# A change to a kernel

A Trainium2 kernel in raw Bass. Each change is traced through the code before it is run; then its result is given, and at the end why.

## The inputs

From the reference program:

~~~python
D_MODEL = 1024
BATCH = 1
SEQ = 256
DEPTH = 2
N_MEM = 256
EPS = 1e-6
MOBA_HEADS = 8
MOBA_HEAD_DIM = 64
MOBA_BLOCK = 256
MOBA_TOPK = 3
MOBA_Q_CHUNK = 64
A_WIDTH = MOBA_HEADS * MOBA_HEAD_DIM
POOL_WINDOWS = (2, 4, 8, 16)
POOL_GROUP = 128
POOL_WIDTH = POOL_GROUP * len(POOL_WINDOWS)
EV_IN = 3 * A_WIDTH + POOL_WIDTH
EV_MIX = A_WIDTH + POOL_WIDTH
SGU_GROUPS = 4
SGU_GROUP = 128
SGU_CHUNK = 128
SGU_WIDTH = SGU_GROUPS * SGU_GROUP
DN_HEADS = 4
DN_HEAD_DIM = 128
DN_WIDTH = DN_HEADS * DN_HEAD_DIM
DN_CONV = 4
DN_CHUNK = 64
OD_SPLITS = [2 * SGU_WIDTH, 2 * SGU_WIDTH + 3 * DN_WIDTH,
             2 * SGU_WIDTH + 4 * DN_WIDTH, 2 * SGU_WIDTH + 4 * DN_WIDTH + DN_HEADS]
OD_IN = 2 * SGU_WIDTH + 4 * DN_WIDTH + 2 * DN_HEADS
OD_MIX = SGU_WIDTH + DN_WIDTH
XATTN_HEADS = 4
XATTN_HEAD_DIM = D_MODEL // XATTN_HEADS
D_FF = 256 * ((8 * D_MODEL // 3 + 255) // 256)
FFN_CONV = 3
N_EVEN = (DEPTH + 1) // 2
N_ODD = DEPTH // 2
RET_HEADS = 4
RET_DK = 256
NSA_HD = 64
def setup_inputs(seed=0):
    out = dict(first_inputs(seed))
    for name, value in second_inputs(seed + 1).items():
        if name != "x":
            out[name + "_2"] = value
    return out
def setup_inputs(seed=0):
    import zlib
    import numpy as np
    out = dict(_drawn_inputs(seed))
    spreads = {}
    factors = {'mem_norm': 8.0,
     'norm_xattn': 8.0,
     'sgu_ln_g': 8.0,
     'sgu_ln_b': 8.0,
     'sgu_b': 6.03,
     'dn_norm_g': 6.533,
     'norm_mix_g_2': 5.153,
     'cmp_pos_k_2': 8.0,
     'cmp_pos_v_2': 8.0,
     'norm_ffn_g_2': 5.214,
     'norm_final_g_2': 5.466}
    for name, (base, spread) in spreads.items():
        noise = np.random.default_rng([zlib.crc32(name.encode()), seed]).standard_normal(out[name].shape)
        drawn = base * np.exp(spread * noise) if base else spread * noise
        out[name] = __import__('jax').numpy.asarray(drawn.astype(out[name].dtype))
    for name, factor in factors.items():
        out[name] = (out[name] * factor).astype(out[name].dtype)
    return out
~~~

## The kernel

This version passes the check below. Parts that the changes do not touch are left out, as marked.

~~~python
from contextlib import ExitStack
import math
import numpy as np
import concourse.bass as bass
from concourse import mybir
F32 = mybir.dt.float32
F32R = mybir.dt.float32r
ALU = mybir.AluOpType
ACT = mybir.ActivationFunctionType
AX = mybir.AxisListType
P = 128
SEQ = 256
# ... lines 13 to 22 left out
DN_HEADS, DN_CHUNK, DN_CONV = 4, 64, 4
D_FF = 2816
FF_UNITS = D_FF // 256
FF_TILES = D_FF // P
# ... lines 27 to 49 left out
    at, table = 0, {}
# ... lines 51 to 54 left out
def constants():
# ... lines 56 to 64 left out
    for h in range(RET_HEADS):
        lg = math.log(1.0 - 2.0 ** (-5.0 - h))
        for lo, hi, k0, q0 in ((0, 256, 0, 0), (256, 384, 128, 128)):
            diff = (q0 + np.arange(hi - lo))[None, :] - (k0 + i)[:, None]
            dec[:, h, lo:hi] = np.where(diff >= 0, np.exp(np.maximum(diff, 0) * lg), 0.0) / 16.0
    c["decay"] = dec.reshape(P, -1)
    pool = np.zeros((P, 4, TT, SEQ), np.float64)
    for g, w in enumerate(POOL_WINDOWS):
# ... lines 73 to 79 left out
    end = np.arange(N_CMP) * CMP_STRIDE + CMP_LEN - 1
    c["fold"] = np.tile(np.eye(32), (4, 1))
    c["cmpmask"] = np.stack([(t * P + i)[:, None] >= end[None, :] for t in range(TT)], 1).reshape(P, -1)
    dist = np.arange(512) - 256
# ... lines 84 to 87 left out
    oh[bucket, np.arange(512)] = 1.0
    c["bucket"] = oh
    c["bucket_rev"] = oh[:, ::-1]
    same = (i[:, None] // DN_CHUNK) == (i[None, :] // DN_CHUNK)
    c["cum"] = same & (i[:, None] <= i[None, :])
    c["total"] = same
    c["chunk0"] = np.broadcast_to((i[:, None] < DN_CHUNK), (P, P))
    c["chunk1"] = np.broadcast_to((i[:, None] >= DN_CHUNK), (P, P))
    c["ones"] = np.ones((P, P))
# ... lines 97 to 106 stand in the diff
        table[name] = (at, a.shape[1])
        parts.append(a)
        at += a.shape[1]
    return table, np.ascontiguousarray(np.concatenate(parts, 1))
ROW_LOADS, CONST_LOADS, PARAMS = 15, 16, 3
WARM = 10
BIAS_LOADS = 12
CONST, CONST_DATA = constants()
# ... lines 115 to 118 left out
class Banks:
    def __init__(self, full, empty):
        self.full, self.empty = full, empty
        self.used = [0] * len(full)
        self.uses = {}
    def take(self, pe, key, b):
        n = self.used[b]
        assert key not in self.uses, key
        self.uses[key] = (b, n)
        self.used[b] += 1
        if n:
            pe.wait_ge(self.empty[b], n)
    def wait_full(self, eng, key):
        b, n = self.uses[key]
        eng.wait_ge(self.full[b], n + 1)
    def wait_emptied(self, eng, key):
        b, n = self.uses[key]
        eng.wait_ge(self.empty[b], n + 1)
class Steps:
    def __init__(self, sem, names):
        self.sem, self.names, self.marked = sem, names, 0
    def mark(self, name):
        assert self.names[self.marked % len(self.names)] == name, (name, self.names[self.marked % len(self.names)])
        self.marked += 1
        return self.sem, 1
    def after(self, name, i=0):
        return self.sem, i * len(self.names) + self.names.index(name) + 1
def build(nc, I, consts, out):
    ctx = ExitStack()
    with ctx:
# ... lines 149 to 162 left out
        ident = sb("ident", [P, P])
# ... lines 164 to 166 left out
        sums = sb("sums", [P, 6, 2])
# ... lines 168 to 177 left out
        nothing = sb("nothing", [P, P + PIECE], F32R)
# ... lines 179 to 181 left out
        small = sb("small", [P, 24, 8])
# ... lines 183 to 191 left out
        def at(off, *shape):
            n = int(np.prod(shape))
            v = region[:, off:off + n]
            if len(shape) == 2:
                v = v.rearrange("p (a b) -> p a b", a=shape[0])
            if len(shape) == 3:
                v = v.rearrange("p (a b c) -> p a b c", a=shape[0], b=shape[1])
            return v, off + n
# ... lines 200 to 202 left out
        c_total, o = at(o, P)
        c_chunk0, o = at(o, P)
        c_chunk1, o = at(o, P)
        c_ones, o = at(o, P)
# ... lines 207 to 213 stand in the diff
        e_v, o = at(o, TT, 512)
        e_p, o = at(o, TT, 512)
        i_rows, _ = at(o, N_ROWS_PAD // P, P)
        e_pooled, o = at(o, 4, SEQ)
# ... lines 218 to 235 left out
        d_kb, o = at(o, 8, P)
        d_vb, o = at(o, 8, P)
        d_kd, o = at(o, 8, P)
        d_A, o = at(o, 8, P)
        d_QK, o = at(o, 8, P)
        d_B, o = at(o, 8, P)
        d_U, o = at(o, 8, P)
# ... lines 243 to 249 stand in the diff
        c_decay, o = at(o, RET_HEADS, 384)
        c_cos, o = at(o, SEQ)
        c_sin, o = at(o, SEQ)
        c_cmp, o = at(o, TT, N_CMP)
# ... lines 254 to 293 left out
        d_wT, d_u = d_B, d_T
# ... lines 295 to 300 left out
        bank = [ctx.enter_context(nc.psum_tensor(f"bank{b}", [P, 512], F32)) for b in range(8)]
        full = [sem(f"bank_full{b}") for b in range(8)]
        empty = [sem(f"bank_empty{b}") for b in range(8)]
# ... lines 304 to 324 left out
        const_loads = sem("const_loads")
# ... lines 326 to 536 left out
        B = Banks(full, empty)
# ... lines 538 to 540 left out
        DV = Steps(dn_dve, ["scaled0", "conv0", "scaled1", "conv1", "shifted", "squares", "g", "scaled2", "conv2", "logs", "diag_a", "diag_b",
                            "shift_a", "shift_b", "vn", "A", "T00", "T01", "QK", "o0", "d_out0", "o1", "d_out1"])
        DP = Steps(dn_pool, [f"B{v}{t}" for v in range(2) for t in range(TT)] + ["gate", "zero_vn"]
# ... lines 544 to 589 left out
        def _(pe):
            mm, tr = nc.tensor.matmul, nc.tensor.transpose
# ... lines 592 to 861 left out
            tr(bank[3][:, 0:EARLY_ROWS], i_rows[0:EARLY_ROWS, 0, :], ident[0:EARLY_ROWS, 0:EARLY_ROWS]).then_inc(full[3], 1)
# ... lines 863 to 932 left out
            def pooled():
                for t in range(TT):
                    B.wait_emptied(pe, ("ep", "t", t))
                pe.wait_ge(const_loads, CONST_LOADS * 16)
# ... lines 937 to 968 left out
            def square_sums():
                pe.wait_ge(*DV.after("squares"))
# ... lines 971 to 975 left out
            def turn_sums():
# ... lines 977 to 981 left out
                pe.wait_ge(*DV.after("g"))
# ... lines 983 to 986 left out
            def decay_rows(n, src, step):
                pe.wait_ge(*DV.after(step))
# ... lines 989 to 995 left out
            def rows_b():
                decay_rows("rowb", d_T, "diag_b")
# ... lines 998 to 1013 left out
            for g in range(SGU_G):
                m = tr(bank[5][:, g * P:(g + 1) * P], d_ws[:, g, :], ident[:, :])
# ... lines 1016 to 1025 left out
            def turn_dmix(k0, banks):
                for k, b in zip((k0, k0 + 1), banks):
                    B.take(pe, ("dmixT", k), b)
                    for t in range(TT):
                        if k == 0:
# ... lines 1031 to 1041 stand in the diff
            for t in range(TT):
                B.take(pe, ("sgu", t), 6 + t)
                for g in range(SGU_G):
                    m = mm(bank[6 + t][:, g * P:(g + 1) * P], d_wsT[:, g, :], d_zv[:, t, g * P:(g + 1) * P], start=True, stop=True)
                m.then_inc(full[6 + t], 1)
            for v in range(1, 6):
                for t in range(TT):
# ... lines 1049 to 1057 stand in the diff
                    if v > 1:
                        B.wait_emptied(pe, ("Y", v - 1, t))
# ... lines 1060 to 1075 stand in the diff
            def values_and_keys(t):
                B.wait_emptied(pe, ("YT", 5, t))
                b = (6, 0)[t]
# ... lines 1079 to 1091 stand in the diff
            B.wait_emptied(pe, ("u", 0))
            for name, b, left in (("kv", 7, d_kd), ("o2", 6, d_QK)):
                B.take(pe, (name, 0), b)
                for a in range(4):
                    m = mm(bank[b][:, a * P:(a + 1) * P], left[0:DN_CHUNK, a, :], d_u[0:DN_CHUNK, a, :], start=True, stop=True)
                m.then_inc(full[b], 1)
            values_and_keys(1)
            for c in range(1, 4):
                t, e = c // 2, c % 2
                B.wait_emptied(pe, ("kv", c - 1))
                B.wait_emptied(pe, ("wT", t))
                B.take(pe, ("ws", c), 4)
                for a in range(4):
                    m = mm(bank[4][:, a * P:(a + 1) * P], d_wT[:, 4 * t + a, :], d_state[:, a, :], start=True, stop=True)
                m.then_inc(full[4], 1)
                B.take(pe, ("o1", c), 5)
                for a in range(4):
                    m = mm(bank[5][:, a * P:(a + 1) * P], d_cv[:, a, t * P:(t + 1) * P], d_state[:, a, :], start=True, stop=True)
                m.then_inc(full[5], 1)
# ... lines 1111 to 1120 left out
            def turn_d_out():
                for t in range(TT):
                    pe.wait_ge(*DV.after(f"d_out{t}"))
                    for k in range(4, 8):
                        if t == 0:
                            B.take(pe, ("dmixT", k), k)
                        m = tr(bank[k][:, t * P:(t + 1) * P], xs[:, t, k * P:(k + 1) * P], ident[:, :])
# ... lines 1128 to 1133 left out
            for i in range(2):
# ... lines 1135 to 1254 left out
                def turn_mix(n):
                    for t in range(TT):
                        B.wait_emptied(pe, (f"{L}onsa{n}", "t", t))
                    for k in range(4 * n, 4 * n + 4):
                        b = 4 + k % 4
                        B.take(pe, ("mixT2", L, k), b)
                        for t in range(TT):
                            m = tr(bank[b][:, t * P:(t + 1) * P], xs[:, t, k * P:(k + 1) * P], ident[:, :])
# ... lines 1263 to 1269 left out
        def _(sp):
            sp.dma_start(ident[:, :], consts[:, CONST["ident"][0]:CONST["ident"][0] + P]).then_inc(ident_loaded, 16)
            x_src = I["x"][0].rearrange("(t p) n -> p t n", p=P)
            sp.dma_start(h[:, :, 0:512], x_src[:, :, 0:512]).then_inc(x_loads, 16)
            sp.dma_start(first_weights, first_source).then_inc(first_quarter, 16)
            def half_free(name, j):
                if name in SPLIT:
                    sp.wait_ge(w_lo_ready, first_piece[name] + last_piece_of(name, j) + 1)
                else:
                    sp.wait_ge(unit_read, whole_number[name] + 1)
            def short(name):
                return name in BY_ROWS and pieces(name) != PIECES
            def load_table():
                for j, name in enumerate(("bucket", "bucket_rev")):
                    c = CONST[name][0]
                    sp.dma_start(onehot[j][0:BUCKETS + 1, :], consts[0:BUCKETS + 1, c:c + 512]).then_inc(table_loads, 16)
                sp.dma_start(rel[0:BUCKETS, :], I["rel_bias_2"]).then_inc(table_loads, 16)
            def load_constants():
                for dst, name in ((c_pool.rearrange("p a b c -> p (a b c)"), "pool"), (c_causal, "causal"), (c_cum, "cum"),
                                  (c_total, "total"), (c_chunk0, "chunk0"), (c_chunk1, "chunk1"), (c_ones, "ones"),
                                  (c_dmask, "dmask"), (c_dmask_t, "dmask_t"), (c_upper, "upper")):
# ... lines 1291 to 1297 stand in the diff
                sp.dma_start(dn_row[:, 1, :], I["dn_a_log"].broadcast_to([P, 4])).then_inc(const_loads, 16)
                sp.dma_start(dn_g[:, :], I["dn_norm_g"].broadcast_to([P, P])).then_inc(const_loads, 16)
                assert CONST_LOADS == 16
            for n, (name, halves) in enumerate(units):
                if n == RING:
                    sp.dma_start(i_mem, I["mem"][0].rearrange("(t p) n -> p t n", p=P)).then_inc(mem_loads, 16)
                if n == RING + 1:
                    load_constants()
                for j, loads in enumerate(halves):
                    if n == 0 and j == 1:
                        sp.dma_start(h[:, :, 512:D], x_src[:, :, 512:D]).then_inc(x_second, 16)
# ... lines 1309 to 1315 left out
                    for dst, src in loads:
                        sp.dma_start(dst(n % RING), src).then_inc(landed[n % RING][j], 16)
            for t in range(TT):
                sp.wait_ge(h_done, t + 1)
                sp.dma_start(out[0][t * P:(t + 1) * P, 512:D], xs[:, t, 512:D]).then_inc(stored, 16)
            sp.wait_ge(stored, 64)
        @block.gpsimd
        def _(pool):
# ... lines 1324 to 1339 left out
            def remainders(*names, first=0, end=None):
                for name in names:
                    for p in range(first, end or pieces(name)):
                        pool.wait_ge(w_hi_ready, first_piece[name] + (p + 1))
                        src, view = piece_of(name, index[name] % RING, p)
                        tt(view(w_lo), src, view(w_hi), ALU.subtract).then_inc(w_lo_ready, 1)
# ... lines 1346 to 1357 left out
            for q in range(2):
                m = tt(mem_lo[:, 4 * q:4 * q + 4, :], memT[:, 4 * q:4 * q + 4, :], mem_hi[:, 4 * q:4 * q + 4, :], ALU.subtract)
# ... lines 1360 to 1373 left out
            ts(mv[:, 0:2, 1], mv[:, 0:2, 1], EPS, None, ALU.add)
            pool.drain()
            tt(mv[:, 0:2, 1], mv[:, 0:2, 1], half[:, 0:2], ALU.pow).then_inc(*sgu_pool.mark("rstd"))
            remainders("odg", first=HELD - 1)
# ... lines 1378 to 1389 stand in the diff
                        v_ = d_gate[:, t, :].rearrange("p (a b) -> p a b", a=4)
                        m = tt(v_, v_, dn_g[:, :].rearrange("p (o n) -> p o n", o=1).broadcast_to([P, 4, P]), ALU.mult)
                    m.then_inc(*DP.mark("gate"))
                    B.wait_full(pool, ("vN", 1))
                    nc.gpsimd.memset(d_vn.rearrange("p e n -> p (e n)"), 0.0).then_inc(*DP.mark("zero_vn"))
            remainders("1mix0", end=HELD)
            for t in range(TT):
                pool.wait_ge(*DA.after(f"osq{t}"))
                w = np.s_[:, 22, 4 * t:4 * t + 4]
                ts(small[w], small[w], 1.0 / P, EPS, ALU.mult, ALU.add)
                pool.drain()
                tt(small[w], small[w], half[:, 0:4], ALU.pow).then_inc(*DP.mark(f"orstd{t}"))
# ... lines 1402 to 1406 left out
            for i in range(2):
# ... lines 1408 to 1418 left out
                for a, following in enumerate((f"{L}gr1", f"{L}gr2", f"{L}gr3", f"{L}ma0")):
# ... lines 1420 to 1432 left out
        def _(act):
            A = nc.scalar.activation
            def copy(o, i_, **kw):
                return A(o, i_, ACT.Copy, **kw)
            def round_weights(name, first=0, end=None, read=None):
# ... lines 1438 to 1441 left out
                for p in range(first, end or pieces(name)):
# ... lines 1443 to 1453 left out
                    copy(view(w_hi), src).then_inc(w_hi_ready, 1)
# ... lines 1455 to 1460 left out
            def high_x(key, ks):
                z, g = NORMS.index(key), gains(key)
                for k in ks:
                    half_key, src = turned_bank(key, k)
                    B.wait_full(act, half_key)
                    copy(x_hi[:, k, :], src, scale=g(k)).then_inc(x_hi_ready, 1)
            def high_mix(L, ks):
                for k in ks:
                    B.wait_full(act, ("mixT2", L, k))
                    copy(x_hi[:, k, :], bank[4 + k % 4][:, 0:SEQ]).then_inc(mixed_hi_ready, 1)
# ... lines 1471 to 1492 left out
            def probabilities(pair):
                for par in range(2):
                    B.wait_full(act, (pair.key, "T", par))
                    copy(turned[:, pair.pt0 + par, :], bank[6 * par][:, 0:384]).then_inc(empty[6 * par], 1)
# ... lines 1497 to 1512 left out
            def probabilities_cross(hd):
                B.wait_full(act, (hd.key, "T"))
                b = B.uses[(hd.key, "T")][0]
                copy(turned_cross[:, hd.at % 2, :], bank[b][:, :]).then_inc(empty[b], 1)
            def evacuate(key, dst, **kw):
                b = B.uses[key][0]
                B.wait_full(act, key)
                n = int(np.prod(dst.shape[1:]))
                src = bank[b][:, 0:n]
                if len(dst.shape) == 3:
                    src = src.rearrange("p (a b) -> p a b", a=dst.shape[1])
                f = kw.pop("func", ACT.Copy)
                A(dst, src, f, **kw).then_inc(empty[b], 1)
# ... lines 1526 to 1553 left out
            copy(xs_table, bank[4][0:NSA_HEADS, 0:3 * P]).then_inc(empty[4], 1)
            B.wait_emptied(act, "table")
            act.dma_start(scratch.rearrange("q a x -> a q x"),
                          xs_table.unsqueeze(1).broadcast_to([NSA_HEADS, P, 3 * P])).then_inc(table_saved, 16)
# ... lines 1558 to 1579 left out
            def ffn_conv(L):
                first_unit(f"{L}up0", f"{L}f")
                r0 = ROWS["ffn_conv"][0] + L * 3 * 2 * FF_TILES + 2 * 2 * FF_TILES
                def last_tap(j, q):
# ... lines 1584 to 1589 left out
                    for c in range(2):
                        row = r0 + q * FF_TILES + 2 * j + c
# ... lines 1592 to 1617 left out
            def load_block2(part):
                if part == 0:
                    act.dma_start(gain_row, I["final_norm"].rearrange("(o n) -> o n", o=1).broadcast_to([P, D])).then_inc(gain_loads, 16)
                    for dst, name in ((c_cos, "cos"), (c_sin, "sin"), (c_decay.rearrange("p a b -> p (a b)"), "decay"),
                                      (c_cmp.rearrange("p a b -> p (a b)"), "cmpmask"), (c_fold, "fold")):
                        c, w = CONST[name]
                        act.dma_start(dst, consts[:, c:c + w]).then_inc(block2_loads, 16)
# ... lines 1625 to 1633 left out
            act.dma_start(d_lng, I["sgu_ln_g"].broadcast_to([P, 512])).then_inc(params_loaded, 16)
            act.dma_start(d_lnb, I["sgu_ln_b"].broadcast_to([P, 512])).then_inc(params_loaded, 16)
            r_conv = ROWS["dn_conv"][0] + (DN_CONV - 1) * 12
            def last_tap(j):
                act.wait_ge(*DV.after(f"scaled{j}"))
# ... lines 1639 to 1641 left out
                m.then_inc(*DA.mark(f"tap{j}"))
            def silu(j):
                act.wait_ge(*DV.after(f"conv{j}"))
                v = d_cv[:, 4 * j:4 * j + 4, :]
                A(v, v, ACT.Silu).then_inc(*DA.mark(f"silu{j}"))
# ... lines 1647 to 1659 left out
            m.then_inc(*DA.mark("beta"))
# ... lines 1661 to 1663 left out
            act.wait_ge(*DV.after("shifted"))
            A(small[:, 1, :], small[:, 0, :], ACT.Abs).then_inc(*DA.mark("abs"))
# ... lines 1666 to 1670 left out
            A(small[:, 3, :], small[:, 2, :], ACT.Ln, bias=1.0).then_inc(*DA.mark("softplus"))
# ... lines 1672 to 1676 left out
            copy(small[:, 6:8, :].rearrange("p a b -> p (a b)"), bank[5][:, 0:16])
# ... lines 1678 to 1681 left out
            A(small[:, 10:12, :].rearrange("p a b -> p (a b)"), small[:, 20:22, :].rearrange("p a b -> p (a b)"),
              ACT.Ln).then_inc(*DA.mark("rates"))
            act.wait_ge(*DV.after("logs"))
            A(small[:, 16:19, :].rearrange("p a b -> p (a b)"), small[:, 16:19, :].rearrange("p a b -> p (a b)"),
              ACT.Exp).then_inc(*DA.mark("factors"))
# ... lines 1687 to 1692 left out
            act.wait_ge(*DV.after("shift_a"))
            for c in range(8):
                m = A(d_A[:, c, :], d_A[:, c, :], ACT.Exp, bias=small[:, 14, c:c + 1], scale=-1.0)
            m.then_inc(*DA.mark("decay_a"))
            round_weights("odg", HELD - 1, HELD)
            act.wait_ge(*DV.after("shift_b"))
            for c in range(8):
                m = A(d_QK[:, c, :], d_QK[:, c, :], ACT.Exp, bias=small[:, 15, c:c + 1])
            m.then_inc(*DA.mark("decay_b"))
            round_weights("odg", HELD)
            gelu("zu", d_zu)
            for t in range(TT):
                evacuate(("odg", "t", t), d_gate[:, t, :], func=ACT.Silu, scale=rstd[:, t:t + 1])
            def high_dmix(ks):
                for k in ks:
                    B.wait_full(act, ("dmixT", k))
                    b = B.uses[("dmixT", k)][0]
# ... lines 1710 to 1716 stand in the diff
                evacuate(("u", t), d_u[:, 4 * t:4 * t + 4, :])
                evacuate(("wT", t), d_wT[:, 4 * t:4 * t + 4, :])
            round_weights("1mix0", 0, HELD, read=("odg", "t", 1))
            for t in range(TT):
                act.wait_ge(*DV.after(f"o{t}"))
                for a in range(4):
                    m = A(d_A[:, 4 * t + a, :], xs[:, t, 512 + a * P:512 + (a + 1) * P], ACT.Square, accum_out=small[:, 22, 4 * t + a:4 * t + a + 1])
                m.then_inc(*DA.mark(f"osq{t}"))
            round_weights("1mix0", HELD, HELD + 1)
            high_dmix(range(4, 8))
# ... lines 1727 to 1730 left out
            for i in range(2):
# ... lines 1732 to 1736 left out
                for a in range(RET_HEADS):
                    round_weights(f"{L}vr{a + 1}" if a < 3 else f"{L}gr0")
                    for t in range(TT):
                        evacuate((f"{L}vr{a}", "t", t), r_v[:, a, t, :], scale=rstd[:, t:t + 1])
                def retention_high(a):
                    for t in range(TT):
                        B.wait_full(act, ("rT", L, a, t))
                        copy(rt_hi[:, 4 * a:4 * a + 4, t * P:(t + 1) * P],
                             bank[4 + t][:, :].rearrange("p (a b) -> p a b", a=4)).then_inc(rt_hi_ready, 1)
                for a, following in enumerate((f"{L}gr1", f"{L}gr2", f"{L}gr3", f"{L}ma0")):
                    round_weights(following, 0, HELD - 1)
                    for t in range(TT):
                        evacuate((f"{L}gr{a}", "t", t), r_g[:, t, a * RET_DV:(a + 1) * RET_DV], func=ACT.Silu, scale=rstd[:, t:t + 1])
# ... lines 1750 to 1774 left out
                def hidden_copy(j):
                    B.wait_full(act, ("hid", L, j))
                    copy(n_hid[j], bank[6][:, 0:256]).then_inc(empty[6], 1)
# ... lines 1778 to 1803 left out
                A(n_pc[:, :, :, 0:N_CMP].rearrange("p t a n -> p (t a) n"), n_pc[:, :, :, 0:N_CMP].rearrange("p t a n -> p (t a) n"),
                  ACT.Exp).then_inc(*NA.mark("exp"))
# ... lines 1806 to 1823 left out
                m.then_inc(*NA.mark("gate"))
# ... lines 1825 to 1842 left out
                if i:
                    B.wait_full(act, (f"3up{FF_UNITS - 1}", 3))
                    act.dma_start(gain_row, I["norm_final_g_2"].rearrange("(o n) -> o n", o=1).broadcast_to([P, D])).then_inc(gain_loads, 16)
# ... lines 1846 to 1853 left out
            for t in range(TT):
                copy(xs[:, t, 0:512], xs[:, t, 0:512], scale=rstd[:, t:t + 1]).then_inc(out_done, 1)
# ... lines 1856 to 1859 left out
        def _(dve):
            tt, ts, stt = nc.vector.tensor_tensor, nc.vector.tensor_scalar, nc.vector.scalar_tensor_tensor
# ... lines 1862 to 1866 left out
            def mean_square(src, dst):
# ... lines 1868 to 1876 left out
                stt(dst, h_mv[:, :, 1], EPS, dst, ALU.add, ALU.add).then_inc(ms_ready, 1)
# ... lines 1878 to 1883 left out
            def low_x(key, ks):
                z, g = NORMS.index(key), gains(key)
                for k in ks:
                    half_key, src = turned_bank(key, k)
                    dve.wait_ge(x_hi_ready, KT * z + k + 1)
                    stt(x_lo[:, k, :], src, g(k), x_hi[:, k, :], ALU.mult, ALU.subtract).then_inc(empty[4 + k % 4], 1)
# ... lines 1890 to 1905 left out
            def evacuate_split(key, where):
# ... lines 1907 to 1912 left out
                tt(lo, src, hi, ALU.subtract).then_inc(empty[b], 1)
# ... lines 1914 to 1921 left out
            def evacuate_turned(*name, i=0):
                for t in range(TT):
                    for q in range(2):
# ... lines 1925 to 1927 left out
                        tt(x_lo[v], bank[4 + 2 * t + q][:, :].rearrange("p (a b) -> p a b", a=4), x_hi[v],
                           ALU.subtract).then_inc(empty[4 + 2 * t + q], 1)
            def finish():
# ... lines 1931 to 1955 left out
                for t in range(TT):
                    stt(xs[halves_[2 + t]], h[halves_[2 + t]], rstd[:, t:t + 1], gain_row[:, 512:D], ALU.mult, ALU.mult).then_inc(h_done, 1)
# ... lines 1958 to 2006 left out
            def evacuate(key, dst):
                b = B.uses[key][0]
                B.wait_full(dve, key)
                src = bank[b][:, 0:int(np.prod(dst.shape[1:]))]
                if len(dst.shape) == 3:
                    src = src.rearrange("p (a b) -> p a b", a=dst.shape[1])
                nc.vector.tensor_copy(dst, src).then_inc(empty[b], 1)
# ... lines 2014 to 2020 left out
            def evacuate_scaled(key, dst, scale=1.0):
                b = B.uses[key][0]
                B.wait_full(dve, key)
                stt(dst, bank[b][:, :].rearrange("p (a b) -> p a b", a=2), scale, two(R_b[:, :]), ALU.mult, ALU.mult).then_inc(empty[b], 1)
# ... lines 2025 to 2051 left out
            tt(rel_r[:, NSA_HEADS:2 * NSA_HEADS], rel[:, :], rel_r[:, 0:NSA_HEADS], ALU.subtract).then_inc(table_split, 1)
# ... lines 2053 to 2079 left out
            dve.wait_ge(const_loads, CONST_LOADS * 16)
# ... lines 2081 to 2098 left out
            for q in range(2):
# ... lines 2100 to 2108 left out
                tt(x_lo[v], mixT[v], x_hi[v], ALU.subtract).then_inc(empty[b], 1)
# ... lines 2110 to 2143 left out
            def split_hidden(v, hi, lo, j):
# ... lines 2145 to 2147 left out
                tt(lo[:, 2 * j:2 * j + 2, :], v, hi[:, 2 * j:2 * j + 2, :], ALU.subtract).then_inc(ff_h, 1)
            def ffn_conv(L):
# ... lines 2150 to 2152 left out
                def earlier_taps(j, q):
                    b, y = B.uses[(f"{L}up{j}", q)][0], f_y[j % 2]
                    dve.wait_ge(ff_in, 2 * (L * FF_UNITS + j) + q + 1)
                    for tap in (1, 0):
# ... lines 2157 to 2159 left out
                        for c in range(2):
                            row = r0 + tap * 2 * FF_TILES + q * FF_TILES + 2 * j + c
# ... lines 2162 to 2186 left out
            def convolution(j):
# ... lines 2188 to 2193 left out
                m.then_inc(*DV.mark(f"scaled{j}"))
# ... lines 2195 to 2204 left out
                nc.vector.tensor_copy(small[:, 22, 0:1], small[:, 15, 0:1]).then_inc(*DV.mark(f"conv{j}"))
# ... lines 2206 to 2214 left out
            nc.vector.tensor_copy(small[:, 22, 0:1], small[:, 0, 0:1]).then_inc(*DV.mark("shifted"))
            B.wait_full(dve, "wsT")
            dve.wait_ge(params_loaded, PARAMS * 16)
            tt(d_wsT, bank[5][:, :].rearrange("p (a b) -> p a b", a=4),
               c_upper.rearrange("p (o n) -> p o n", o=1).broadcast_to([P, 4, P]), ALU.mult).then_inc(empty[5], 1)
            dve.wait_ge(*DA.after("silu1"))
            tt(d_sq, d_cv[:, 0:8, :], d_cv[:, 0:8, :], ALU.mult).then_inc(*DV.mark("squares"))
# ... lines 2222 to 2224 left out
            stt(pair(4), pair(4), -1.0, small[:, 19:20, 0:4].broadcast_to([P, 2, 4]), ALU.mult, ALU.mult).then_inc(*DV.mark("g"))
# ... lines 2226 to 2245 left out
            nc.vector.tensor_copy(small[:, 22, 0:1], small[:, 15, 0:1]).then_inc(*DV.mark("logs"))
            eye = ident[:, :].rearrange("p (o n) -> p o n", o=1).broadcast_to([P, 8, P])
            for dst, s, step in ((d_U, 12, "diag_a"), (d_T, 13, "diag_b")):
                tt(dst, eye, spread(S(s), P), ALU.mult).then_inc(*DV.mark(step))
            def shift(dst, n, mask, op, step):
                for t in range(TT):
                    B.wait_full(dve, (n, t))
                    tt(dst[:, 4 * t:4 * t + 4, :], bank[6 + t][:, :].rearrange("p (a b) -> p a b", a=4),
                       mask.rearrange("p (o n) -> p o n", o=1).broadcast_to([P, 4, P]), op).then_inc(empty[6 + t], 1)
                drain()
                nc.vector.tensor_copy(small[:, 22, 0:1], small[:, 15, 0:1]).then_inc(*DV.mark(step))
            shift(d_A, "rowa", c_dmask, ALU.add, "shift_a")
# ... lines 2258 to 2260 left out
            for t in range(TT):
                B.wait_full(dve, ("kN", t))
                src = bank[4 + t][:, :].rearrange("p (a b) -> p a b", a=4)
                tt(d_kb[:, 4 * t:4 * t + 4, :], src, spread(small[:, 16, 4 * t:4 * t + 4], P), ALU.mult)
                tt(d_kd[:, 4 * t:4 * t + 4, :], src, spread(small[:, 17, 4 * t:4 * t + 4], P), ALU.mult).then_inc(empty[4 + t], 1)
            shift(d_QK, "rowb", c_dmask_t, ALU.subtract, "shift_b")
# ... lines 2267 to 2272 left out
            m.then_inc(*SG.mark("stats"))
            dve.wait_ge(*sgu_pool.after("rstd"))
            for t in range(TT):
                ts(d_zv[:, t, :], d_zv[:, t, :], mv[:, t, 0:1], mv[:, t, 1:2], ALU.subtract, ALU.mult)
# ... lines 2277 to 2279 left out
                    m = tt(d_zv[:, t, :], d_zv[:, t, :], v, op)
            m.then_inc(*DV.mark("vn"))
            dve.wait_ge(*DA.after("decay_a"))
            for t in range(TT):
# ... lines 2284 to 2290 stand in the diff
            for t in range(TT):
# ... lines 2292 to 2303 stand in the diff
                b = B.uses[("kq", t)][0]
                v = d_QK[:, 4 * t:4 * t + 4, :]
                tt(v, bank[b][:, :].rearrange("p (a b) -> p a b", a=4), v, ALU.mult).then_inc(empty[b], 1)
            drain()
            nc.vector.tensor_copy(small[:, 22, 0:1], small[:, 15, 0:1]).then_inc(*DV.mark("QK"))
            def low_dmix(ks):
                for k in ks:
                    b = B.uses[("dmixT", k)][0]
                    dve.wait_ge(mixed_hi_ready, k + 1)
                    tt(x_lo[:, k, :], bank[b][:, 0:SEQ], x_hi[:, k, :], ALU.subtract).then_inc(empty[b], 1)
# ... lines 2314 to 2316 left out
            for t in range(TT):
                B.wait_full(dve, ("sgu", t))
                for g in range(SGU_G):
                    m = stt(xs[:, t, g * P:(g + 1) * P], bank[6 + t][:, g * P:(g + 1) * P], vecs[:, b0 + g:b0 + g + 1],
                            d_zu[:, t, g * P:(g + 1) * P], ALU.add, ALU.mult)
                m.then_inc(empty[6 + t], 1)
# ... lines 2323 to 2332 stand in the diff
            dve.wait_ge(*DP.after("zero_vn"))
            dve.wait_ge(*DP.after("gate"))
            def d_out(t):
                dve.wait_ge(*DP.after(f"orstd{t}"))
                for a in range(4):
                    o = xs[:, t, 512 + a * P:512 + (a + 1) * P]
                    m = stt(o, o, small[:, 22, 4 * t + a:4 * t + a + 1], d_gate[:, t, a * P:(a + 1) * P], ALU.mult, ALU.mult)
                m.then_inc(*DV.mark(f"d_out{t}"))
# ... lines 2341 to 2343 left out
            nc.vector.tensor_copy(xs[0:DN_CHUNK, 0, 512:1024], bank[6][0:DN_CHUNK, :]).then_inc(empty[6], 1)
            for c in range(1, 4):
# ... lines 2346 to 2349 left out
                tt(d_vn[lo:hi, e, :], d_u[lo:hi, 4 * t:4 * t + 4, :].rearrange("p a b -> p (a b)"), bank[4][lo:hi, :],
                   ALU.subtract).then_inc(empty[4], 1)
                if c < 3:
                    B.wait_full(dve, ("kv", c))
                    for a in range(4):
                        m = stt(d_state[:, a, :], d_state[:, a, :], small[:, 8 + e, 4 * t + a:4 * t + a + 1], bank[7][:, a * P:(a + 1) * P],
# ... lines 2356 to 2365 left out
                if e:
                    nc.vector.tensor_copy(small[:, 23, 4 + t:5 + t], small[:, 23, 2:3]).then_inc(*DV.mark(f"o{t}"))
# ... lines 2368 to 2383 left out
            for i in range(2):
# ... lines 2385 to 2416 left out
                def retention_low(a):
                    for t in range(TT):
# ... lines 2419 to 2421 left out
                        tt(rt_lo[where], bank[4 + t][:, :].rearrange("p (a b) -> p a b", a=4), rt_hi[where],
                           ALU.subtract).then_inc(empty[4 + t], 1)
                for a in range(RET_HEADS):
# ... lines 2425 to 2434 left out
                    for t, r, b, o in tiles:
                        if a >= 2:
                            B.wait_emptied(dve, ("rT", L, a - 2, t))
                        ts(o, bank[b][:, :], mv[:, r, 0:1], mv[:, r, 1:2], ALU.subtract, ALU.mult).then_inc(empty[b], 1)
# ... lines 2439 to 2474 left out
                m.then_inc(*ND.mark("x"))
# ... lines 2476 to 2501 left out
                tt(flat, flat, spread(n_s[:, 0, :], N_CMP), ALU.subtract).then_inc(*ND.mark("cz"))
# ... lines 2503 to 2516 left out
                tt(flat, flat, spread(n_s[:, 0, :], N_CMP), ALU.mult).then_inc(*ND.mark("pc"))
                dve.wait_ge(bias_loads, BIAS_LOADS * 16)
                heads(nsa_heads(i), store_mixed)
                def low_mix(n):
                    for k in range(4 * n, 4 * n + 4):
                        dve.wait_ge(mixed_hi_ready, 8 + 8 * i + k + 1)
                        tt(x_lo[:, k, :], bank[4 + k % 4][:, 0:SEQ], x_hi[:, k, :], ALU.subtract).then_inc(empty[4 + k % 4], 1)
# ... lines 2524 to 2539 left out
                for j in range(FF_UNITS):
                    if f"{L}up{j}" in WIDE:
# ... lines 2542 to 2553 left out
                        for c in range(2):
                            tt(g_lo[:, 2 * j + c, :], products[c][:, 0:SEQ], g_hi[:, 2 * j + c, :],
                               ALU.subtract).then_inc(empty[B.uses[(f"{L}up{j}", 2 + c)][0]], 1)
# ... lines 2557 to 2570 left out
                    tt(g_lo[:, 2 * j:2 * j + 2, :], v, g_hi[:, 2 * j:2 * j + 2, :], ALU.subtract).then_inc(empty[b], 1)
# ... lines 2572 to 2586 left out
def kernel(**inputs):
# ... lines 2588 to 2596 left out
    consts = nc.dram_tensor("constants", CONST_DATA.shape, F32, kind="ExternalInput").ap()
# ... lines 2598 to 2601 left out
~~~

## The check

Each version is built for the chip and then run in the instruction-level simulator with its race detector on. The run must end, and the outputs must be finite and agree with the reference within bounds. A version can fail by a data race, a semaphore race, a deadlock, NaN or inf, wrong values, a read of memory that it has not written, or a refusal by the build. The simulator fills memory that was never written with NaN and refuses most reads of bytes that still belong to an earlier tile. The race detector takes semaphore waits and drains, with what follows from them, as order. Queue order serves between TensorE's matmuls and transposes, except in the row-tile case below; on another engine it does not order a compute instruction's write after an earlier compute instruction's read, whatever the distance. It also counts as data races, when nothing orders them, two engines on one PSUM bank and 32-partition quadrant, reads included; two matmuls from different row tiles of one tiling mode into one bank and quadrant; and two Pool instructions in which different Q7 cores both read or both write the same 16 partitions, the cores being counted from each operand's start partition. A wait on an engine's compute instruction covers its earlier compute instructions. Most reads of SBUF or PSUM bytes last written under another tensor's name are refused, padding included.

## Change 1, to the kernel above

~~~diff
--- before.py
+++ after.py
@@ -97,10 +97,12 @@
     lower = same & (i[:, None] >= i[None, :])
     c["dmask"] = np.where(lower, 0.0, FAR)
     c["dmask_t"] = np.where(lower.T, 0.0, FAR)
-    diff = i[:, None] ^ i[None, :]
+    row, col = i[:, None] % DN_CHUNK, np.arange(DN_CHUNK)[None, :]
+    diff = row ^ col
     c["upper"] = i[:, None] <= i[None, :]
     for level in range(6):
-        c[f"level{level}"] = (i[:, None] > i[None, :]) & (diff >= 2 ** level) & (diff < 2 ** (level + 1))
+        c[f"level{level}"] = (row > col) & (diff >= 2 ** level) & (diff < 2 ** (level + 1))
+    c["chunk_eye"] = row == col
     at, table, parts = 0, {}, []
     for name, a in c.items():
         a = np.asarray(a, np.float32)
@@ -207,7 +209,8 @@
         c_dmask, o = at(o, P)
         c_dmask_t, o = at(o, P)
         c_upper, o = at(o, P)
-        c_level, o = at(o, 6, P)
+        c_level, o = at(o, 12, DN_CHUNK)
+        d_eye = c_level[:, 6, :]
         memT, a1 = at(o, KT, SEQ)
         e_qT, o = at(a1, 4, SEQ)
         e_kT, o = at(o, 4, SEQ)
@@ -243,7 +246,15 @@
         d_T, o = at(o, 8, P)
         d_X, o = at(o, 8, P)
         d_state, o = at(o, 4, P)
+        b_A, o = at(o, 8, DN_CHUNK)
         assert o <= REGION, o
+        def in_blocks(v, j=0):
+            return v.rearrange("p a b -> p (a b)")[:, j * 8 * DN_CHUNK:(j + 1) * 8 * DN_CHUNK].rearrange("p (a b) -> p a b", b=DN_CHUNK)
+        b_U, b_T, b_X = in_blocks(d_U), in_blocks(d_T), in_blocks(d_X)
+        b_B = [in_blocks(d_B, j) for j in range(2)]
+        def blocks_of(bank_):
+            return bank_[:, 0:4 * DN_CHUNK].rearrange("p (a b) -> p a b", b=DN_CHUNK)
+        CHUNKS = [np.s_[j * DN_CHUNK:(j + 1) * DN_CHUNK] for j in range(2)]
         d_zu, d_zv, d_lng, d_lnb = E[:, 0:2, :], E[:, 2:4, :], E[:, 4, :], E[:, 5, :]
         d_ws, d_wsT = (PT[:, j * 512:(j + 1) * 512].rearrange("p (a b) -> p a b", a=4) for j in range(2))
         bias, o = at(0, NSA_HEADS, 384)
@@ -1031,11 +1042,16 @@
                             B.wait_emptied(pe, ("sgu", t))
                         m = tr(bank[b][:, t * P:(t + 1) * P], xs[:, t, k * P:(k + 1) * P], ident[:, :])
                     m.then_inc(full[b], 1)
+            def block_products(out, t, left, right=None):
+                for a in range(4):
+                    for r in CHUNKS:
+                        moving = ident[r, r] if right is None else right[r, 4 * t + a, :]
+                        m = mm(out[r, a * DN_CHUNK:(a + 1) * DN_CHUNK], left[r, 4 * t + a, :], moving, start=True, stop=True)
+                return m
             for t in range(TT):
                 pe.wait_ge(*DP.after(f"B0{t}"))
                 B.take(pe, ("X", 0, t), 4 + t)
-                for a in range(4):
-                    m = tr(bank[4 + t][:, a * P:(a + 1) * P], d_B[:, 4 * t + a, :], ident[:, :])
+                m = block_products(bank[4 + t], t, b_B[0])
                 m.then_inc(full[4 + t], 1)
             key_products("kq", 0, 2 - 2 * (index["odg"] % 2))
             pe.wait_ge(*DV.after("vn"))
@@ -1049,9 +1065,7 @@
                     pe.wait_ge(*DP.after(f"B{v}{t}"))
                     B.wait_emptied(pe, ("YT", v - 1, t) if v > 1 else ("X", 0, t))
                     B.take(pe, ("X", v, t), 4 + t)
-                    for a in range(4):
-                        c = 4 * t + a
-                        m = mm(bank[4 + t][:, a * P:(a + 1) * P], d_B[:, c, :], d_U[:, c, :], start=True, stop=True)
+                    m = block_products(bank[4 + t], t, b_B[v % 2], b_U)
                     m.then_inc(full[4 + t], 1)
                 for t in range(TT):
                     B.wait_emptied(pe, ("X", v, t))
@@ -1060,16 +1074,12 @@
                     else:
                         pe.wait_ge(*DV.after(f"T0{t}"))
                     B.take(pe, ("YT", v, t), 0 + t)
-                    for a in range(4):
-                        c = 4 * t + a
-                        m = mm(bank[t][:, a * P:(a + 1) * P], d_T[:, c, :], d_X[:, c, :], start=True, stop=True)
+                    m = block_products(bank[t], t, b_T, b_X)
                     m.then_inc(full[t], 1)
                     if v == 5:
                         continue
                     B.take(pe, ("Y", v, t), 6 + t)
-                    for a in range(4):
-                        c = 4 * t + a
-                        m = mm(bank[6 + t][:, a * P:(a + 1) * P], d_X[:, c, :], d_T[:, c, :], start=True, stop=True)
+                    m = block_products(bank[6 + t], t, b_X, b_T)
                     m.then_inc(full[6 + t], 1)
                 if v in (2, 3):
                     turn_dmix(2 * (v - 2), (2, 3))
@@ -1079,13 +1089,15 @@
                 B.take(pe, ("u", t), b)
                 for a in range(4):
                     c = 4 * t + a
-                    m = mm(bank[b][:, a * P:(a + 1) * P], d_U[:, c, :], d_vb[:, c, :], start=True, stop=True)
+                    for r in CHUNKS:
+                        m = mm(bank[b][r, a * P:(a + 1) * P], b_U[r, c, :], d_vb[r, c, :], start=True, stop=True)
                 m.then_inc(full[b], 1)
                 b = (4, 1)[t]
                 B.take(pe, ("wT", t), b)
                 for a in range(4):
                     c = 4 * t + a
-                    m = mm(bank[b][:, a * P:(a + 1) * P], d_kb[:, c, :], d_U[:, c, :], start=True, stop=True)
+                    for j, r in enumerate(CHUNKS):
+                        m = mm(bank[b][:, a * P + j * DN_CHUNK:a * P + (j + 1) * DN_CHUNK], d_kb[r, c, :], b_U[r, c, :], start=True, stop=True)
                 m.then_inc(full[b], 1)
             values_and_keys(0)
             pe.wait_ge(*DV.after("QK"))
@@ -1291,7 +1303,7 @@
                     c, w = CONST[name]
                     sp.dma_start(dst, consts[:, c:c + w]).then_inc(const_loads, 16)
                 c = CONST["level0"][0]
-                sp.dma_start(c_level.rearrange("p a b -> p (a b)"), consts[:, c:c + 6 * P]).then_inc(const_loads, 16)
+                sp.dma_start(c_level[:, 0:7, :].rearrange("p a b -> p (a b)"), consts[:, c:c + 7 * DN_CHUNK]).then_inc(const_loads, 16)
                 sp.dma_start(e_poolw, I["pool_w"][0].rearrange("g c d -> c g d")).then_inc(const_loads, 16)
                 sp.dma_start(wba[:, 0:KT * 8].rearrange("p (k n) -> p k n", n=8), I["od_w_in"][0][:, 3072:3080].rearrange("(k p) n -> p k n", p=P)).then_inc(const_loads, 16)
                 sp.dma_start(dn_row[:, 0, :], I["dn_dt_bias"].broadcast_to([P, 4])).then_inc(const_loads, 16)
@@ -1378,12 +1390,12 @@
             pool.wait_ge(*DV.after("A"))
             for v in range(6):
                 for t in range(TT):
-                    if v == 1:
+                    if v == 2:
                         pool.wait_ge(*DV.after(f"T0{t}"))
-                    elif v:
-                        B.wait_full(pool, ("X", v - 1, t))
+                    elif v > 2:
+                        B.wait_full(pool, ("X", v - 2, t))
                     w = np.s_[:, 4 * t:4 * t + 4, :]
-                    tt(d_B[w], d_A[w], c_level[:, v:v + 1, :].broadcast_to([P, 4, P]), ALU.mult).then_inc(*DP.mark(f"B{v}{t}"))
+                    tt(b_B[v % 2][w], b_A[w], c_level[:, v:v + 1, :].broadcast_to([P, 4, DN_CHUNK]), ALU.mult).then_inc(*DP.mark(f"B{v}{t}"))
                 if v == 1:
                     for t in range(TT):
                         B.wait_emptied(pool, ("odg", "t", t))
@@ -1710,7 +1722,8 @@
                     copy(x_hi[:, k, :], bank[b][:, 0:SEQ]).then_inc(mixed_hi_ready, 1)
             for v in range(1, 6):
                 for t in range(TT):
-                    evacuate(("X", v, t), d_X[:, 4 * t:4 * t + 4, :])
+                    B.wait_full(act, ("X", v, t))
+                    copy(b_X[:, 4 * t:4 * t + 4, :], blocks_of(bank[4 + t])).then_inc(empty[4 + t], 1)
                 if v in (3, 4):
                     high_dmix((2 * (v - 3), 2 * (v - 3) + 1))
             for t in range(TT):
@@ -2284,7 +2297,9 @@
                 B.wait_full(dve, ("kk", t))
                 for a in range(4):
                     c = 4 * t + a
-                    m = stt(d_A[:, c, :], bank[4 + t][:, a * P:(a + 1) * P], small[:, 5, c:c + 1], d_A[:, c, :], ALU.mult, ALU.mult)
+                    for j, r in enumerate(CHUNKS):
+                        k0 = a * P + j * DN_CHUNK
+                        m = stt(b_A[r, c, :], bank[4 + t][r, k0:k0 + DN_CHUNK], small[r, 5, c:c + 1], d_A[r, c, r], ALU.mult, ALU.mult)
                 m.then_inc(empty[4 + t], 1)
             drain()
             nc.vector.tensor_copy(small[:, 22, 0:1], small[:, 15, 0:1]).then_inc(*DV.mark("A"))
@@ -2292,12 +2307,12 @@
                 B.wait_full(dve, ("vN", t))
                 tt(d_vb[:, 4 * t:4 * t + 4, :], bank[6 + t][:, :].rearrange("p (a b) -> p a b", a=4),
                    spread(small[:, 5, 4 * t:4 * t + 4], P), ALU.mult).then_inc(empty[6 + t], 1)
-            eye = ident[:, :].rearrange("p (o n) -> p o n", o=1).broadcast_to([P, 4, P])
+            eye = d_eye.rearrange("p (o n) -> p o n", o=1).broadcast_to([P, 4, DN_CHUNK])
             for t in range(TT):
                 w = np.s_[:, 4 * t:4 * t + 4, :]
                 B.wait_full(dve, ("X", 0, t))
-                tt(d_U[w], eye, bank[4 + t][:, :].rearrange("p (a b) -> p a b", a=4), ALU.subtract).then_inc(empty[4 + t], 1)
-                tt(d_T[w], eye, d_B[w], ALU.subtract).then_inc(*DV.mark(f"T0{t}"))
+                tt(b_U[w], eye, blocks_of(bank[4 + t]), ALU.subtract).then_inc(empty[4 + t], 1)
+                tt(b_T[w], eye, b_B[0][w], ALU.subtract).then_inc(*DV.mark(f"T0{t}"))
             dve.wait_ge(*DA.after("decay_b"))
             for t in range(TT):
                 B.wait_full(dve, ("kq", t))
@@ -2323,10 +2338,10 @@
             drain()
             for v in range(1, 6):
                 for t in range(TT):
-                    for n, dst, b in (("YT", d_U, t), ("Y", d_T, 6 + t))[0:1 if v == 5 else 2]:
+                    for n, dst, b in (("YT", b_U, t), ("Y", b_T, 6 + t))[0:1 if v == 5 else 2]:
                         B.wait_full(dve, (n, v, t))
                         w = dst[:, 4 * t:4 * t + 4, :]
-                        tt(w, w, bank[b][:, :].rearrange("p (a b) -> p a b", a=4), ALU.subtract).then_inc(empty[b], 1)
+                        tt(w, w, blocks_of(bank[b]), ALU.subtract).then_inc(empty[b], 1)
                 if v in (3, 4):
                     low_dmix((2 * (v - 3), 2 * (v - 3) + 1))
                 drain()
~~~

### Trace

1. Hunks in order.
- Constants: `level0..5` become [128, 64] masks on `i % 64`; `chunk_eye` is added after `level5`.
- `c_level` becomes 12×64; `d_eye` is slot 6.
- New `b_A` (8×64); views `b_U`, `b_T`, `b_X`, `b_B[0..1]`, `blocks_of`, `CHUNKS`.
- PE: `block_products` replaces the transposes of ("X",0,t), banks 4+t.
- PE: ("X",v,t), ("YT",v,t), ("Y",v,t) use `block_products`, banks 4+t, t, 6+t.
- PE: ("u",t) split by chunk, banks 6/0; ("wT",t) split by chunk, banks 4/1.
- SP: level load becomes 7×64 columns, still one increment of `const_loads`.
- Pool: waits move from v==1 and ("X",v-1,t) to v==2 and ("X",v-2,t); output alternates over `b_B[v % 2]`.
- ACT: explicit copy of 256 columns into `b_X`.
- DVE: `b_A` written per chunk; `eye` from `d_eye`; `b_U`, `b_T` updates.

2. Constants and space. `c_level` was 6×128 = 768 floats and is 12×64 = 768, so later offsets stay. The table holds six levels and `chunk_eye` consecutively, 7×64 = 448 columns, matching the DMA. Slots 7 to 11 are unwritten; Pool reads slots 0 to 5 and DVE slot 6. DVE has waited `const_loads` at `CONST_LOADS * 16`, and the DMA count is unchanged. `b_A` adds 512 floats, 2 KiB per partition; `REGION` is left out, so the total cannot be formed. Whether another view overlaps those bytes is also in lines left out.

3. DVE writes of `b_A`. For t=0, a=0: j=0 reads bank 4 partitions 0–63, columns 0–63; j=1 reads partitions 64–127, columns 64–127. For t=1, a=3, j=1: bank 5, k0 = 448, columns 448–511, c=7. These are the diagonal blocks, as is `d_A[r, c, r]`. All operands of one instruction start on the same partition. All of `b_A` is written before `drain()` and mark "A", which Pool waits for. `m` is the last instruction, so `empty[4 + t]` is incremented once per t.

4. Pool and `b_B`. Each view is 8×64 = 512 floats: `b_B[0]` is floats 0–511 of `d_B`, `b_B[1]` 512–1023. Does an overwrite pass a reader?
- v=0 and v=1 write fresh halves.
- v=2 overwrites `b_B[0][w]`, read by PE in ("X",0,t) and by DVE in `T0{t}`. Pool waits `T0{t}`; DVE issued it after `B.wait_full(dve, ("X", 0, t))`, so both readers are covered.
- v=3 overwrites `b_B[1]`, read by ("X",1,t): waits full ("X",1,t).
- v=5 waits ("X",3,t), the last reader of `b_B[1]`.
Liveness: ("X",v-2,t) needs only `B{v-2}{t}`, already marked. The removed wait at v==1 guarded `d_B` only; the gate block keeps its own `wait_emptied` on "odg".

5. Aliases. `b_U` slice t is floats 256t to 256t+255 of `d_U`, where the diagonal for "rowa" lay. DVE passed both `wait_full` in `shift(d_A, ...)` and `shift(d_QK, ...)` before writing `b_U` and `b_T`, so the PE's reads of `d_U` and `d_T` are done. `d_u = d_T` is written after ("u",t) is full, later than the last PE read of `b_T` for that t. For ("u",0), ACT writes floats 0–511 of `d_T`, covering `b_T` of t=1, read in ("YT",5,1); that matmul group precedes ("u",0) on the PE, and a wait covers earlier instructions. DVE's last write of `b_T` for t=1 is ("Y",4,1), waited for by the PE before ("YT",5,1). `d_wT = d_B` follows the same chain. All are views of `region`, so no name changes.

6. `block_products`, values. `left[r, c, :]` is [64, 64]; the product with `ident[r, r]` is the block transposed, as `tr` gave. Products of block-diagonal matrices equal the per-block products. Output partitions r, columns a×64 to a×64+63, fill columns 0–255 on all 128 partitions, which is what `blocks_of` reads. Every matmul has `start=True, stop=True`, so nothing accumulates.

7. `block_products`, bank conflict. For a=0 the first matmul has operands on partitions 0–63 and output on partitions 0–63; the second has operands on 64–127 and output on 64–127. The Trainium skill, "TensorE: Matmul & The Clock Gate", states that the tile's row comes from the operands' start partition and its column from the output's start partition. The tiles are (0,0) and (64,64): different row tiles, same bank. Do they share a quadrant? Row tile 0 writes quadrants 0–1 and row tile 64 writes quadrants 2–3, for every a. The check counts bank and quadrant together, and these are disjoint. When a bank is reused, each quadrant again gets the same row tile, after the `empty` wait in `take`.

8. ("u",t). `bank[b][r, a * P:(a + 1) * P]` with `b_U[r, c, :]` stationary [64, 64] and `d_vb[r, c, :]` moving [64, 128]. The output is on partitions r, so the row tiles again keep to separate quadrants of bank 6 (t=0) and bank 0 (t=1).

9. ("wT",t). The line is `mm(bank[b][:, a * P + j * DN_CHUNK:a * P + (j + 1) * DN_CHUNK], d_kb[r, c, :], b_U[r, c, :], ...)`. The stationary operand is [64, 128], so the output spans all 128 partitions.
- t=0, a=0, j=0: operands on partitions 0–63, bank 4, columns 0–63, quadrants 0–3.
- t=0, a=0, j=1: operands on partitions 64–127, bank 4, columns 64–127, quadrants 0–3.
- t=1, a=3: j=0 columns 384–447, j=1 columns 448–511, bank 1, the same pattern.
Both have K=64 and M=128, one tiling mode, row tiles 0 and 64. Is there an order between them? The loop holds no wait and no drain; only the last matmul carries `then_inc(full[b], 1)`. The check does not accept queue order across row tiles. The Trainium skill, "PSUM — Partial Sum Buffer", states that different row tiles cannot access one bank at once, that software must synchronise them, and that such a pair in one bank and quadrant raised the collision error on the chip. The columns are disjoint, but the rule goes by bank and quadrant. The values would be right; the pair is unordered.

10. Remaining places. ACT increments `empty[4 + t]` once per ("X",v,t), as `evacuate` did, so bank counts hold. The `DP` and `DV` marks keep their names and order. DVE reads one PSUM operand per instruction, and Pool touches SBUF only.

11. Weighing. Steps 3 to 8 close on printed waits and on disjoint quadrants. The `REGION` assertion, which would come earlier, cannot be summed, and the growth is 2 KiB. Step 9 gives a conflict present on every schedule, first at ("wT",0) in bank 4 between j=0 and j=1. The forecast is a data race from two row tiles writing one bank and quadrant.

Verdict before the run: it fails with a data race (chance of passing: 5 in 100).

### Result

The version failed with a data race.

~~~text
PsumBankConflict: PSUM bank conflict (core 0): PE WRITE(bank4) and the earlier PE WRITE(bank4) both use PSUM bank 4, partitions 0-31, and nothing orders them: the earlier instruction is PE instruction #3282 and engine PE is only synchronized with PE instructions through #3265. PSUM collision: two Tensor Engine matmuls from different row tiles (stationary operands at SBUF partitions 0 and 64, tiling mode 64x128) write the same PSUM bank quadrant (partitions 0-127 and 0-127) without ordering. The PE array runs different row tiles of one tiling mode concurrently; on trn2 this is NRT error 1004 (PSUM_COLLISION) at 4 or more fp32 columns per matmul and silently wrong sums at 1-2 columns.
Prior Instruction I-4289 :  PE Matmult wait:S[bank_empty4]>=26 out=[dt.float32@bank4_set:[[512, 128], [1, 64]]] in=[dt.float32@region_set+18560:[[23300, 64], [1, 64]], dt.float32@region_set+12416:[[23300, 64], [1, 128]]] start_tensor_calc=True stop_tensor_calc=True tile_size=(64, 128) tile_position=(0, 0) 
Current Instruction I-4290 :  PE Matmult out=[dt.float32@bank4_set+64:[[512, 128], [1, 64]]] in=[dt.float32@region_set+1509760:[[23300, 64], [1, 64]], dt.float32@region_set+1503616:[[23300, 64], [1, 128]]] start_tensor_calc=True stop_tensor_calc=True tile_size=(64, 128) tile_position=(64, 0) 
~~~

## Trying a fix

Step 9 found this: I-4289 and I-4290 are `("wT", 0)` for a=0, j=0 and j=1, at `bank4_set` offsets 0 and 64, tile positions (0, 0) and (64, 0). The repair needs a completion wait between the row tiles, in both calls of `values_and_keys`.

~~~diff
--- before.py
+++ after.py
@@ -335,4 +335,5 @@
         mem_loads = sem("mem_loads")
         const_loads = sem("const_loads")
+        wt_first_rows = sem("wt_first_rows")
         params_loaded = sem("params_loaded")
         bias_loads = sem("bias_loads")
@@ -1095,7 +1096,10 @@
                 b = (4, 1)[t]
                 B.take(pe, ("wT", t), b)
-                for a in range(4):
-                    c = 4 * t + a
-                    for j, r in enumerate(CHUNKS):
+                for j, r in enumerate(CHUNKS):
+                    if j:
+                        m.then_inc(wt_first_rows, 1)
+                        pe.wait_ge(wt_first_rows, t + 1)
+                    for a in range(4):
+                        c = 4 * t + a
                         m = mm(bank[b][:, a * P + j * DN_CHUNK:a * P + (j + 1) * DN_CHUNK], d_kb[r, c, :], b_U[r, c, :], start=True, stop=True)
                 m.then_inc(full[b], 1)
~~~

The four matmuls of row tile 0 now complete before the first of row tile 64, so each `wT` bank has one row tile at a time. The counts are 1 for t=0 and 2 for t=1; `full[b]` still rises once per use. Columns stay disjoint, so values hold. The new risks are one more semaphore, which should fit, and a later fault in the block layout that the stop hid. A pass is likely. Chance of passing: 87 in 100.

The patched version passed the check.

The pass confirms that the completion wait between the two 64-row halves of `("wT", t)` closes the conflict, and that one more semaphore fits; the patched version was not run on a chip. This cures the fault. It gives up the overlap of the two row tiles in `wT` and keeps the rest of the change. `block_products` and the `("u", t)` loop still put both row tiles in one bank on disjoint quadrants, which the check accepts.

## Why change 1 failed

Two row tiles of one tiling mode may not write one PSUM bank and quadrant unordered, whatever the columns; the race message and the check both say so. The original kernel used one 128-row matmul per `a`, so it had no row tiles here.

A run on the chip would be harmed: the Trainium skill, "PSUM — Partial Sum Buffer", reports error 1004 for such a pair from 4 fp32 columns per matmul, and these write 64. That page also quotes the vendor as forbidding a shared bank with no quadrant exception, which is wider than the message.

The trace in hindsight. Step 9 decided it and holds. Step 4's "needs only `B{v-2}{t}`" is too narrow: before ("X", v, t) the PE also waits for ("YT", v - 1, t), or ("X", 0, t), to be emptied. Step 11's "Steps 3 to 8 close on printed waits" says too much, as the next paragraphs show.

Steps 2 and 11 left `REGION` open; the build succeeded, so `b_A` fits. Steps 2, 4 ("fresh halves") and 5 (the PE's read of `d_U` for "rowa") rested on left-out lines; the patched version keeps that code and passed.

Steps 7 and 8 closed on disjoint quadrants. The patched version keeps those loops, so the check accepts them. The vendor wording cited in step 9 has no quadrant exception, and nothing here was run on the chip, so whether tiles (0,0) and (64,64) may share a bank there stays open.

To carry over. When a 128-row matmul is split into 64-row halves, write down each half's operand start partition and its output bank and partitions. Halves from different row tiles whose outputs share a bank and quadrant, with no order between them, conflict even on disjoint columns. Put the outputs in separate banks, or order the halves with a completion wait or a drain. Separate quadrants of one bank satisfy the check as well, with the question for the chip left open above.
